# A change to a kernel

A Trainium2 kernel in Tile for eight cores. Each change is traced through the code before it is run; then its result is given, and at the end why.

## The inputs

From the reference program:

~~~python
D_MODEL = 1024
BATCH = 1
SEQ = 256
DEPTH = 2
CTX_LEN = 256
GRID_W = 64
ROPE_DIM = 32
ROPE_BASE = 10000.0
DA_HEADS = 6
DA_QK = ROPE_DIM
DA_V = 2 * DA_QK
NA_HEADS = 6
NA_DIM = 64
NA_KH = 8
NA_KW = 16
MLA_HEADS = 4
MLA_Q_RANK = 256
MLA_KV_RANK = 128
MLA_NOPE = 64
MLA_ROPE = ROPE_DIM
MLA_V = 64
MIX_WIDTH = DA_HEADS * DA_V + NA_HEADS * NA_DIM + MLA_HEADS * MLA_V
SPLITS = (DA_HEADS * 2 * DA_QK, DA_HEADS * 2 * DA_QK, DA_HEADS * DA_V,
          NA_HEADS * NA_DIM, NA_HEADS * NA_DIM, NA_HEADS * NA_DIM,
          MLA_Q_RANK, MLA_KV_RANK, MLA_ROPE)
W_IN_COLS = sum(SPLITS)
SPLIT_POINTS = tuple(int(v) for v in np.cumsum(SPLITS)[:-1])
DA_SCALE = DA_QK ** -0.5
NA_SCALE = NA_DIM ** -0.5
MLA_SCALE = (MLA_NOPE + MLA_ROPE) ** -0.5
D_FF = 2816
CONV_W = 3
Q_BLOCK = 128
LN_EPS = 1e-6
NEG_INF = -1e30
DEEPNORM_ALPHA = (2 * DEPTH) ** 0.25
DEEPNORM_BETA = (8 * DEPTH) ** -0.25
kernel_name = "hybrid_diffmla_natten_convffn_dit"
~~~

The reference program's inputs, by name, type and shape, before any split over the cores:

~~~text
x: bfloat16 [1, 256, 1024]
c: bfloat16 [1, 1024]
ctx: bfloat16 [1, 256, 1024]
c_ctx: bfloat16 [1024]
w_ada: bfloat16 [2, 1024, 6144]
b_ada: bfloat16 [2, 6144]
w_in: bfloat16 [2, 1024, 2720]
lam_q1: bfloat16 [2, 32]
lam_k1: bfloat16 [2, 32]
lam_q2: bfloat16 [2, 32]
lam_k2: bfloat16 [2, 32]
diff_norm_w: bfloat16 [2, 64]
na_rpb: bfloat16 [2, 6, 15, 31]
mla_q_norm_w: bfloat16 [2, 256]
mla_kv_norm_w: bfloat16 [2, 128]
w_uq: bfloat16 [2, 256, 384]
w_ukv: bfloat16 [2, 128, 512]
w_out: bfloat16 [2, 1024, 1024]
ln1_g: bfloat16 [2, 1024]
ln1_b: bfloat16 [2, 1024]
w_up: bfloat16 [2, 1024, 5632]
conv_w: bfloat16 [2, 3, 5632]
conv_b: bfloat16 [2, 5632]
w_down: bfloat16 [2, 2816, 1024]
ln2_g: bfloat16 [2, 1024]
ln2_b: bfloat16 [2, 1024]
~~~

## The kernel

This version passes the check below. Parts that the changes do not touch are left out, as marked.

~~~python
import math
import numpy as np
import ml_dtypes
import concourse.bass as bass
from concourse import mybir
A = mybir.AluOpType
AF = mybir.ActivationFunctionType
AX = mybir.AxisListType
BF = mybir.dt.bfloat16
H = mybir.dt.float16
FR = mybir.dt.float32r
F32 = mybir.dt.float32
ALL = ("core_a", "core_b", "hbm")
GROUPS = [list(range(8))]
L = 2
ALPHA = (2 * L) ** 0.25
EPS = 1e-6
DA_SCALE = 32 ** -0.5
MLA_SCALE = 96 ** -0.5
def input_shard_spec():
    return {
        "x": (None, ALL, None),
# ... lines 23 to 29 left out
    ident = np.eye(128)
# ... lines 31 to 36 left out
    perm = np.zeros((128, 128))
# ... lines 38 to 73 left out
def kernel(tc, ins, outs):
# ... lines 75 to 80 left out
    pid = nc.partition_id()
# ... lines 82 to 84 left out
    V, S, G, P, SY = nc.vector, nc.scalar, nc.gpsimd, nc.tensor, nc.sync
    with tc.sbuf_pool(name="sb", bufs=1) as sb, tc.psum_pool(name="ps", bufs=8) as pp:
        cnt = [0]
        def T(shape, dt, name, **kw):
            cnt[0] += 1
            return sb.tile(shape, dt, name=f"{name}_{cnt[0]}", **kw)
        def PS(dt=F32, cols=512):
            cnt[0] += 1
            return pp.tile([128, cols], dt, name=f"ps_{cnt[0]}", tag="b")
# ... lines 94 to 97 left out
        SY.dma_start(out=blkt[:], in_=cf_d[:, 576:704])
        blk = blkt[:]
        cb = T([128, 512], BF, "cb")
        SY.dma_start(out=cb[:], in_=cb_d[:, :])
        ident, rot, perm, ones = (cb[:, i * 128:(i + 1) * 128] for i in range(4))
# ... lines 103 to 108 left out
        wada, win, wout, wup, wdn = {}, {}, {}, {}, {}
        def load_ada(l):
            wada[l] = T([128, 8, 768], BF, "wada", tag="wada", bufs=1)
            src = ins["w_ada"][l].rearrange("(k p) c -> p k c", p=128)
            for h in range(4):
                SY.dma_start(out=wada[l][:, 2 * h:2 * h + 2, :], in_=src[:, 2 * h:2 * h + 2, :])
# ... lines 115 to 118 left out
        brow = T([12, 128], BF, "brow")
        S.dma_start(out=brow[:], in_=ins["b_ada"].rearrange("l (i p) -> (l i) p", p=128))
        bsel = T([12, 48], BF, "bsel")
        S.dma_start(out=bsel[:], in_=z_d[0:12, 127:175])
        wuq, wuqr, wukv, gcat, wml = {}, {}, {}, {}, {}
        rp0 = T([32, L, 15], BF, "rp0")
        rp = T([32, 2, L, 2, 4], BF, "rp")
# ... lines 126 to 129 left out
        pair = nc.s_assert_within(is_7, 0, 1)
        def load_attn(l):
            w = ins["w_in"][l]
            wml[l] = T([128, 8, 448], BF, "wml")
            SY.dma_start(out=wml[l][:, :, 0:416], in_=w[:, 2304:2720].rearrange("(k p) c -> p k c", p=128))
            gcat[l] = T([128, 3], BF, "gcat")
            SY.dma_start(out=gcat[l][:, 0:2], in_=ins["mla_q_norm_w"][l, :].rearrange("(k p) -> p k", p=128))
            SY.dma_start(out=gcat[l][:, 2:3], in_=ins["mla_kv_norm_w"][l, :].unsqueeze(1))
            win[l] = T([128, 8, 384], BF, "win")
            for dst, seg in enumerate((0, 3, 1, 4, 2, 5)):
                SY.dma_start(out=win[l][:, :, dst * 64:dst * 64 + 64], in_=w[:, bass.ds(head * 64 + seg * 384, 64)].rearrange("(k p) c -> p k c", p=128))
            wuq[l] = T([128, 2, 192], BF, "wuq")
            wukv[l] = T([128, 256], BF, "wukv")
            SY.dma_start(out=wuq[l][:], in_=ins["w_uq"][l, :, bass.ds(pair * 192, 192)].rearrange("(k p) c -> p k c", p=128))
            SY.dma_start(out=wukv[l][:], in_=ins["w_ukv"][l, :, bass.ds(pair * 256, 256)])
        def rot_cols(l):
            src = wml[l][:, :, 384:416].rearrange("p k (x h d) -> p k x h d", h=2, d=8)
            dst = wml[l][:, :, 416:448].rearrange("p k (x h d) -> p k x h d", h=2, d=8)
            G.tensor_scalar(out=dst[:, :, :, 0, :], in0=src[:, :, :, 1, :], scalar1=-1.0, scalar2=None, op0=A.mult)
            G.tensor_copy(out=dst[:, :, :, 1, :], in_=src[:, :, :, 0, :])
            wuqr[l] = T([128, 2, 2, 32], BF, "wuqr")
            for c in range(2):
                src = wuq[l][:, c, :].rearrange("p (a m) -> p a m", a=2)[:, :, 64:96].rearrange("p a (x h d) -> p a x h d", h=2, d=8)
                dst = wuqr[l][:, c].rearrange("p a (x h d) -> p a x h d", h=2, d=8)
                G.tensor_scalar(out=dst[:, :, :, 0, :], in0=src[:, :, :, 1, :], scalar1=-1.0, scalar2=None, op0=A.mult)
                G.tensor_copy(out=dst[:, :, :, 1, :], in_=src[:, :, :, 0, :])
        load_attn(0)
        SY.dma_start(out=zc[:], in_=z_d[:, 0:127])
        for ll in range(L):
            SY.dma_start(out=rp0[0:31, ll, :], in_=ins["na_rpb"][ll, bass.ds(head, 1), :, :].rearrange("o r d -> d (o r)"))
        lamt = T([128, 4, L, 32], BF, "lamt")
# ... lines 161 to 163 left out
        SY.dma_start(out=dnw[:], in_=ins["diff_norm_w"][:, :].rearrange("l d -> d l"))
        lnp, conv = {}, {}
        def load_ln(l, nms):
            for nm in nms:
                t = T([128, 256], BF, nm)
                SY.dma_start(out=t[:], in_=ins[nm][l].rearrange("(j f) -> j f", f=256).unsqueeze(1).broadcast_to([4, 32, 256]))
                lnp[l, nm] = t
        def load_out(l):
            wout[l] = T([128, 8, 1024], BF, "wout", tag="wout", bufs=1)
            src = ins["w_out"][l]
            SY.dma_start(out=wout[l][0:64, 0:6, :], in_=src[0:384, :].rearrange("(r p) c -> p r c", p=64))
            SY.dma_start(out=wout[l][64:128, 0:6, :], in_=src[384:768, :].rearrange("(r p) c -> p r c", p=64))
            SY.dma_start(out=wout[l][:, 6:8, :], in_=src[768:1024, :].rearrange("(r p) c -> p r c", p=128))
        def load_conv(l):
            conv[l] = T([4, 704], BF, "conv")
            SY.dma_start(out=conv[l][0:3, :].rearrange("p (h c) -> p h c", h=2), in_=ins["conv_w"][l].rearrange("r (h c) -> r h c", h=2)[:, :, bass.ds(pid * 352, 352)])
            SY.dma_start(out=conv[l][3:4, :].rearrange("p (h c) -> p h c", h=2), in_=ins["conv_b"][l:l + 1].rearrange("r (h c) -> r h c", h=2)[:, :, bass.ds(pid * 352, 352)])
        def load_ffn(l):
            wup[l] = T([128, 8, 704], BF, "wup", tag="wup", bufs=1)
            for h in range(2):
                SY.dma_start(out=wup[l][:, :, h * 352:h * 352 + 352],
                             in_=ins["w_up"][l, :, bass.ds(pid * 352 + h * 2816, 352)].rearrange("(k p) c -> p k c", p=128))
            wdn[l] = T([128, 3, 1024], BF, "wdn", tag="wdn", bufs=1)
            SY.dma_start(out=wdn[l][:, 0:2, :], in_=ins["w_down"][l, 0:256, :].rearrange("(k p) c -> p k c", p=128))
            SY.dma_start(out=wdn[l][0:96, 2, :], in_=ins["w_down"][l, 256:352, :])
        load_conv(0)
        load_conv(1)
        SY.dma_start(out=cf[:], in_=cf_d[:, 0:576])
# ... lines 192 to 194 left out
        V.tensor_copy(out=idh[:], in_=ident)
        idf = T([128, 128], F32, "idf")
        V.tensor_copy(out=idf[:], in_=ident)
# ... lines 198 to 209 left out
        V.tensor_copy(out=blkr[:], in_=blk)
        sel = T([128, 32], F32, "sel")
        V.tensor_scalar(out=sel[:], in0=blk[:, 0:32], scalar1=1024.0, scalar2=None, op0=A.mult)
        lsnd = {}
# ... lines 214 to 217 left out
        V.tensor_scalar(out=nblk[:], in0=blk, scalar1=-1.0, scalar2=None, op0=A.mult)
# ... lines 219 to 222 left out
        kall = T([128, 2, 512], H, "kall")
        kal2 = T([128, 2, 512], H, "kal2")
# ... lines 225 to 230 left out
        V.tensor_scalar(out=chf[:], in0=pc[:, 0:16], scalar1=0.5, scalar2=None, op0=A.mult)
        silf = T([128, 16], F32, "silf")
        V.scalar_tensor_tensor(out=silf[:], in0=cth[:], scalar=1.0, in1=chf[:], op0=A.add, op1=A.mult)
        sil = T([128, 2, 2, 8], H, "sil")
        sv = silf[:].rearrange("p (c k) -> p c k", c=2)
        V.tensor_copy(out=sil[:, :, 0, :], in_=sv)
        V.tensor_tensor(out=sil[:, :, 1, :], in0=sv, in1=sil[:, :, 0, :], op=A.subtract)
        ada, adab = {}, {}
        def ada_layer(l):
            pa = PS()
            P.matmul(pa[:, 0:24], lhsT=brow[:, :], rhs=bsel[:, l * 24:l * 24 + 24], start=True, stop=False)
            for i in range(6):
                o = pa[:, 4 * i:4 * i + 4]
                for k in range(8):
                    P.matmul(o, lhsT=wada[l][:, k, i * 128:i * 128 + 128], rhs=sil[:, :, :, k].rearrange("p c h -> p (c h)"), start=False, stop=(i == 5 and k == 7))
            snd = T([128, 12], F32, "adas")
            V.tensor_reduce(out=snd[:], in_=pa[:, 0:24].rearrange("p (a h) -> p a h", h=2), op=A.add, axis=AX.X)
            rcv = T([128, 8, 12], F32, "adar")
            with tc.collective(replica_groups=GROUPS, shared_outs=[rcv[:]], sems=1, stream="a") as cc:
                inc = cc.remote_dma_broadcast_einops(rcv[:], snd[:], remote_sem=cc.sems[0], repeat="R p f -> S p R f")
                cc.wait_inc(cc.sems[0], inc, acquire=[rcv[:]])
            a = T([128, 48, 2], F32, "ada")
            V.tensor_copy(out=a[:].rearrange("p g c -> p (g c)"), in_=rcv[:].rearrange("p r f -> p (r f)"))
            for v in (1, 4):
                V.tensor_scalar(out=a[:, v * 8:v * 8 + 8, :], in0=a[:, v * 8:v * 8 + 8, :], scalar1=1.0, scalar2=None, op0=A.add)
            ab = T([128, 48, 2], H, "adab")
            V.tensor_copy(out=ab[:], in_=a[:])
            ada[l], adab[l] = a, ab
        gate = {}
        def make_gate(l, v, s):
            pg = PS()
            ci = 0 if s == "x" else 1
            for k in range(8):
                j, h = k // 2, k % 2
                P.matmul(pg[j * 32:j * 32 + 32, h * 128:h * 128 + 128],
                         lhsT=adab[l][:, v * 8 + k, ci:ci + 1].to_broadcast([128, 32]), rhs=ident, start=True, stop=True)
            g = T([128, 256], BF, "gate")
            S.copy(out=g[:], in_=pg[:, 0:256])
            gate[l, v, s] = g
        def together(*gens):
            gens = list(gens)
            while gens:
                for g in list(gens):
                    try:
                        next(g)
                    except StopIteration:
                        gens.remove(g)
# ... lines 278 to 287 left out
        def norm_T(z, mean, rstd):
# ... lines 289 to 291 left out
            for h in range(2):
                P.transpose(pt[:, h * 128:h * 128 + 128], n[:, h * 128:h * 128 + 128], idf[:])
            return pt
        def ag(snd, stream, name):
            rcv = T([128, 8, 256], BF, name, tag="yr", bufs=1)
            with tc.collective(replica_groups=GROUPS, shared_outs=[rcv[:]], sems=1, stream=stream) as cc:
                inc = cc.remote_dma_broadcast_einops(rcv[:], snd[:], remote_sem=cc.sems[0], repeat="R p f -> S p R f")
                cc.wait_inc(cc.sems[0], inc, acquire=[rcv[:]])
            return rcv
        def agk(snd, stream, name, nk=8):
            rcv = T([128, nk, 8, 32], H, name, tag=name, bufs=3 if name == "hT" else 2)
            with tc.collective(replica_groups=GROUPS, shared_outs=[rcv[:]], sems=1, stream=stream) as cc:
                inc = cc.remote_dma_broadcast_einops(rcv[:], snd[:].rearrange("p (k t) -> p k t", t=32), remote_sem=cc.sems[0], repeat="R p k t -> S p k R t")
                cc.wait_inc(cc.sems[0], inc, acquire=[rcv[:]])
            return rcv[:].rearrange("p k r t -> p k (r t)")
        def vecs(l, v, s):
            ci = 0 if s == "x" else 1
            a = ada[l][:, v * 8:v * 8 + 8, ci]
            return a.rearrange("p (j h) -> p h j", h=2)
        def mod_send(pt, l, vsh, s, stream, lo):
            sc = vecs(l, vsh + 1, s).unsqueeze(3).broadcast_to([128, 2, 4, 32])
            sh = vecs(l, vsh, s).unsqueeze(3).broadcast_to([128, 2, 4, 32])
            t = T([128, 2, 4, 32], F32, "modt", tag="modt", bufs=2)
            V.tensor_tensor(out=t[:], in0=pt[:, 0:256].rearrange("p (h j t) -> p h j t", h=2, j=4), in1=sc, op=A.mult)
            if not lo:
                h = T([128, 256], H, "hsnd")
                V.tensor_tensor(out=h[:].rearrange("p (h j t) -> p h j t", h=2, j=4), in0=t[:], in1=sh, op=A.add)
                hT[s] = agk(h, stream, "hT")
                return
            V.tensor_tensor(out=t[:], in0=t[:], in1=sh, op=A.add)
            tf = t[:].rearrange("p h j t -> p (h j t)")
            h = T([128, 256], H, "hsnd")
            V.tensor_copy(out=h[:], in_=tf)
            hl = T([128, 256], H, "hlsnd")
            hT[s] = agk(h, stream, "hT")
            V.tensor_tensor(out=hl[:], in0=tf, in1=h[:], op=A.subtract)
            hsl[s] = (h, hl)
        hsl = {}
        def latents(l, s):
            h, hl = hsl[s]
            pl = PS()
            for step in range(4):
                hx, half = (h, hl)[step // 2], step % 2
                for g in range(4):
                    i = half * 4 + g
                    P.matmul(pl[g * 32:g * 32 + 32, 0:448], lhsT=hx[:, i * 32:i * 32 + 32], rhs=wml[l][:, 2 * g + half, :], start=(step == 0), stop=(step == 3))
            yield
            pr = T([128, 384], FR, "partr", tag="partr", bufs=1)
            S.copy(out=pr[:], in_=pl[:, 0:384])
            part = T([128, 448], F32, "part", tag="part", bufs=2)
            V.tensor_copy(out=part[:], in_=pl[:, 0:448])
            p2 = PS()
            P.matmul(p2[:, 0:384], lhsT=blkr[:], rhs=pr[:], start=True, stop=True)
            yield
            ss = T([128, 2], F32, "lss", tag="lss", bufs=2)
            sq = T([128, 256], F32, "lsq", tag="pt1", bufs=3)
            S.activation(out=sq[:], in_=p2[:, 0:256], func=AF.Square, scale=1024.0 / 16.0, accum_out=ss[:, 0:1])
            S.activation(out=sq[:, 0:128], in_=p2[:, 256:384], func=AF.Square, scale=1024.0 / math.sqrt(128.0), accum_out=ss[:, 1:2])
            rs = T([128, 2], F32, "rs", tag="rs", bufs=4)
            V.tensor_scalar(out=ss[:], in0=ss[:], scalar1=EPS, scalar2=None, op0=A.add)
            G.tensor_tensor(out=rs[:], in0=ss[:], in1=mhalf[:], op=A.pow)
            yield
            D = T([128, 2, 32], F32, "lD", tag="lD", bufs=2)
            V.tensor_tensor(out=D[:], in0=sel[:].unsqueeze(1).broadcast_to([128, 2, 32]), in1=rs[:].unsqueeze(2).broadcast_to([128, 2, 32]), op=A.mult)
            pq = PS()
            for c in range(2 if s == "x" else 1):
                P.matmul(pq[64:96, 96 + c * 32:128 + c * 32], lhsT=part[:, 384 + c * 32:416 + c * 32], rhs=sel[:], start=True, stop=True)
            for c in range(3):
                P.matmul(pq[:, c * 32:c * 32 + 32], lhsT=part[:, c * 128:c * 128 + 128], rhs=D[:, c // 2, :], start=True, stop=True)
            yield
            t = lsnd[s]
            cs = T([128, 3, 32], F32, "lcs", tag="lcs", bufs=2)
            V.tensor_tensor(out=cs[:], in0=pq[:, 0:96].rearrange("p (c t) -> p c t", c=3), in1=gcat[l][:].unsqueeze(2).broadcast_to([128, 3, 32]), op=A.mult)
            if s == "x":
                kk = T([128, 2, 32], F32, "lkk", tag="lkk", bufs=2)
                V.tensor_tensor(out=kk[64:96], in0=pq[64:96, 96:160].rearrange("p (c t) -> p c t", c=2), in1=csown[64:96], op=A.mult)
                V.tensor_copy(out=t[:, 0:3, :], in_=cs[:])
                V.tensor_tensor(out=t[64:96, 6, :], in0=kk[64:96, 0, :], in1=kk[64:96, 1, :], op=A.add)
            else:
                V.tensor_copy(out=t[:, 0:3, :], in_=cs[:])
                V.tensor_copy(out=t[64:96, 6, :], in_=pq[64:96, 96:128])
            S.copy(out=t[96:128, 6, :], in_=t[64:96, 6, :])
            V.tensor_tensor(out=t[:, 3:6, :], in0=cs[:], in1=t[:, 0:3, :], op=A.subtract)
            hL[s] = agk(t[:].rearrange("p k t -> p (k t)"), s + "l", "hL", 7)
            yield
        KK = [(h, j) for h in range(2) for j in range(4)]
        hT, hL = {}, {}
        pts = {}
        def norm0(s):
# ... lines 381 to 387 left out
            pts[s] = norm_T(xraw[s][:], mean, rstd)
            yield
        together(norm0("c"), norm0("x"))
        rot_cols(0)
        ada_layer(0)
        for s in "cx":
            mod_send(pts[s], 0, 0, s, s, True)
        together(latents(0, "c"), latents(0, "x"))
        gt = T([1, 8], H, "gt")
        gd = SY.dma_start(out=gt[0:1, 0:8], in_=hL["x"][0:1, 0, 0:8])
        with tc.issue_after(gd.ins):
            load_out(0)
            load_ln(0, ("ln1_g", "ln1_b"))
            load_ffn(0)
            load_ln(0, ("ln2_g", "ln2_b"))
            load_ada(1)
            load_attn(1)
            load_ln(1, ("ln1_g", "ln1_b", "ln2_g", "ln2_b"))
        lprod = T([128, 2, L, 32], F32, "lprod")
        V.tensor_tensor(out=lprod[:, 0], in0=lamt[:, 0], in1=lamt[:, 1], op=A.mult)
        V.tensor_tensor(out=lprod[:, 1], in0=lamt[:, 2], in1=lamt[:, 3], op=A.mult)
        lsum = T([128, 2, L], F32, "lsum")
        V.tensor_reduce(out=lsum[:], in_=lprod[:], op=A.add, axis=AX.X)
        lexp = T([128, 2, L], F32, "lexp")
        S.activation(out=lexp[:], in_=lsum[:], func=AF.Exp)
        nlam = T([128, L], F32, "nlam")
        V.tensor_tensor(out=nlam[:], in0=lexp[:, 1, :], in1=lexp[:, 0, :], op=A.subtract)
# ... lines 415 to 420 left out
        CH = [(0, 128), (128, 128), (256, 96)]
        dg, cvb = {}, {}
        def conv_prep(l):
            pcv = PS()
            for i, (o, n) in enumerate(CH):
                for h in range(2):
                    c = (i * 2 + h) * 4
                    P.matmul(pcv[0:n, c:c + 4], lhsT=conv[l][0:4, h * 352 + o:h * 352 + o + n], rhs=ident[0:4, 0:4], start=True, stop=True)
            cw = T([128, 6, 4], F32, "cw")
            V.memset(cw[:], 0.0)
            V.tensor_copy(out=cw[:, 0:4, :], in_=pcv[:, 0:16].rearrange("p (a b) -> p a b", b=4))
            V.tensor_copy(out=cw[0:96, 4:6, :], in_=pcv[0:96, 16:24].rearrange("p (a b) -> p a b", b=4))
            hb = T([128, 6], F32, "hb")
            V.tensor_scalar(out=hb[:], in0=cw[:, :, 3], scalar1=0.5, scalar2=None, op0=A.mult)
            cvb[l] = (cw, hb)
            d = T([128, 6, 3, 128], BF, "dg")
            for i in range(6):
                for t in range(3):
                    V.tensor_scalar(out=d[:, i, t, :], in0=ident, scalar1=cw[:, i, t:t + 1], scalar2=None, op0=A.mult)
            dg[l] = d
        def units(qks, nk, scale, biases):
            return [dict(qk=qk, nk=nk, scale=sc, bias=b) for qk, sc, b in zip(qks, scale, biases)]
        def scores(u):
            qk, nk, bias = u["qk"], u["nk"], u["bias"]
            dm = T([128, 2, 128], FR, "dm", tag="dm", bufs=4)
            n2 = len(qk) - 1
            ms = []
            for qt in range(2):
                ps = PS()
                for n, (q, k) in enumerate(qk):
                    P.matmul(ps[:, 0:nk], lhsT=q[:, qt * 128:qt * 128 + 128], rhs=k[:, 0:nk], start=(n == 0), stop=(n == n2 and bias is None))
                if bias is not None:
                    P.matmul(ps[:, 256:512], lhsT=ident, rhs=bias[:, qt, :], start=False, stop=True)
                m = T([128, 1], F32, "m", tag="m", bufs=8)
                V.tensor_reduce(out=m[:], in_=ps[:, 0:nk], op=A.max, axis=AX.X)
                ms.append(m)
            for qt in range(2):
                V.tensor_scalar(out=dm[:, qt, :], in0=ident, scalar1=ms[qt][:], scalar2=-1.0, op0=A.mult, op1=A.mult)
            u["dm"] = dm
# ... lines 460 to 475 left out
        def values(u, po, i, vs):
            nt = u["nk"] // 128
            for qt in range(2):
                for kt in range(nt):
                    P.matmul(po[:, qt, i, 0:65], lhsT=u["pt"][:, kt, qt * 128:qt * 128 + 128], rhs=va[:, kt, vs, 0:65], start=(kt == 0), stop=(kt == nt - 1))
        def to_mix(mt, mix, scale):
            pt = PS(H)
            for qt in range(2):
# ... lines 484 to 486 left out
            else:
                V.tensor_scalar(out=mix[:], in0=pt[:, 0:256], scalar1=scale, scalar2=None, op0=A.mult)
        def run_units(us, vss):
            po = PS()
            pv = po[:, 0:2 * len(us) * 66].rearrange("p (q u d) -> p q u d", q=2, d=66)
# ... lines 492 to 500 left out
        def rhs_of(h, i):
            return h[:, i, :]
        def proj_a(l, s, want_q):
            h = hT[s]
            w = win[l]
            ks = 256 if s == "x" else 0
            pqk = PS()
            if want_q:
                for i, (hh, j) in enumerate(KK):
                    P.matmul(pqk[:, 0:256], lhsT=w[:, 2 * j + hh, 0:128], rhs=rhs_of(h, i), start=(i == 0), stop=(i == 7))
            for i, (hh, j) in enumerate(KK):
                P.matmul(pqk[:, 256:512], lhsT=w[:, 2 * j + hh, 128:256], rhs=rhs_of(h, i), start=(i == 0), stop=(i == 7))
            pv = PS()
            for tt in range(2):
                for i, (hh, j) in enumerate(KK):
                    P.matmul(pv[:, tt * 128:tt * 128 + 128], lhsT=h[:, i, tt * 128:tt * 128 + 128],
                             rhs=w[:, 2 * j + hh, 256:384], start=(i == 0), stop=(i == 7))
            pvv = pv[:, 0:256].rearrange("p (a b) -> p a b", a=2)
            kt0 = ks // 128
            S.copy(out=va[:, kt0:kt0 + 2, :, 0:64], in_=pvv.rearrange("p a (u d) -> p a u d", u=2))
            if s == "c":
                V.tensor_copy(out=kall[:, 0, 0:256], in_=pqk[:, 256:512])
                if want_q:
                    S.copy(out=qz[s, 0][0:32, :], in_=pqk[0:32, 0:256])
                    V.tensor_copy(out=qz[s, 1][32:64, :], in_=pqk[32:64, 0:256])
                    S.activation(out=qz[s, 2][64:128, :], in_=pqk[64:128, 0:256], func=AF.Copy, scale=0.125)
            else:
                raw = T([64, 512], H, "raw", tag="raw", bufs=1)
                S.copy(out=raw[:], in_=pqk[0:64, :])
                S.activation(out=qz[s, 2][64:128, :], in_=pqk[64:128, 0:256], func=AF.Copy, scale=0.125)
                S.copy(out=kall[64:128, 0, 256:512], in_=pqk[64:128, 256:512])
                pr = PS()
                P.matmul(pr[0:64, :], lhsT=rot[0:64, 0:64], rhs=raw[:], start=True, stop=True)
                t1 = T([64, 512], F32, "t1", tag="t1", bufs=1)
                t2 = T([64, 512], F32, "t2", tag="t2", bufs=1)
                c2 = cos[0:64, :].unsqueeze(1).broadcast_to([64, 2, 256])
                s2 = sin[0:64, :].unsqueeze(1).broadcast_to([64, 2, 256])
                V.tensor_tensor(out=t1[:].rearrange("p (a b) -> p a b", a=2), in0=pqk[0:64, :].rearrange("p (a b) -> p a b", a=2), in1=c2, op=A.mult)
                V.tensor_tensor(out=t2[:].rearrange("p (a b) -> p a b", a=2), in0=pr[0:64, :].rearrange("p (a b) -> p a b", a=2), in1=s2, op=A.mult)
                V.tensor_tensor(out=qz[s, 0][0:32, :], in0=t1[0:32, 0:256], in1=t2[0:32, 0:256], op=A.add)
                V.tensor_tensor(out=qz[s, 1][32:64, :], in0=t1[32:64, 0:256], in1=t2[32:64, 0:256], op=A.add)
                V.tensor_tensor(out=kall[0:64, 0, 256:512], in0=t1[:, 256:512], in1=t2[:, 256:512], op=A.add)
        def scores_a(l, s):
            nk = 512 if s == "x" else 256
            k = kall[:, 0, :]
            us = units([[(qz[s, i][:], k)] for i in range(3)], nk, (DA_SCALE, DA_SCALE, 1.0),
                       (None, None, Bt[:, l] if s == "x" else None))
            for u in us:
                scores(u)
            return us
        def finish_a(l, us, mix):
            pv, rec = run_units(us, (0, 0, 1))
            V.tensor_scalar(out=rec[:, :, 1], in0=rec[:, :, 1], scalar1=nlam[:, l:l + 1], scalar2=None, op0=A.mult)
            a = T([128, 2, 2, 64], F32, "a1", tag="a1", bufs=2)
            V.tensor_tensor(out=a[:], in0=pv[:, :, 0:2, 0:64], in1=rec[:, :, 0:2].unsqueeze(3).broadcast_to([128, 2, 2, 64]), op=A.mult)
            d = T([128, 2, 64], F32, "a2", tag="a2", bufs=2)
            V.tensor_tensor(out=d[:], in0=a[:, :, 0, :], in1=a[:, :, 1, :], op=A.add)
            sq = T([128, 2, 64], F32, "sqa", tag="sqa", bufs=1)
            ss = T([128, 2], F32, "ssa", tag="ssa", bufs=2)
            for qt in range(2):
                S.activation(out=sq[:, qt, :], in_=d[:, qt, :], func=AF.Square, scale=0.125, accum_out=ss[:, qt:qt + 1])
            mt = T([128, 2, 128], H, "mt", tag="mt", bufs=2)
            V.tensor_tensor(out=mt[:, :, 64:128], in0=pv[:, :, 2, 0:64], in1=rec[:, :, 2:3].broadcast_to([128, 2, 64]), op=A.mult)
            rs = T([128, 2], F32, "rs", tag="rs", bufs=4)
            V.tensor_scalar(out=ss[:], in0=ss[:], scalar1=EPS, scalar2=None, op0=A.add)
            G.tensor_tensor(out=rs[:], in0=ss[:], in1=mhalf[:], op=A.pow)
            V.tensor_tensor(out=mt[:, :, 0:64], in0=d[:], in1=rs[:].unsqueeze(2).broadcast_to([128, 2, 64]), op=A.mult)
            to_mix(mt, mix, dnf[:, l:l + 1])
        def split2(dst_hi, dst_lo, src):
            S.copy(out=dst_hi, in_=src)
            V.tensor_tensor(out=dst_lo, in0=src, in1=dst_hi, op=A.subtract)
        def proj_b(l, s, want_q):
            lat = hL[s]
            ks = 256 if s == "x" else 0
            pkn = PS()
            for a in range(2):
                for n in range(2):
                    P.matmul(pkn[0:64, a * 256:a * 256 + 256], lhsT=wukv[l][:, a * 128:a * 128 + 64], rhs=lat[:, 2 + 3 * n, :], start=(n == 0), stop=(n == 1))
            if want_q:
                pqh = PS()
                for a in range(2):
                    for n in range(2):
                        for c in range(2):
                            P.matmul(pqh[0:96, a * 256:a * 256 + 256], lhsT=wuq[l][:, c, a * 96:a * 96 + 96], rhs=lat[:, c + 3 * n, :],
                                     start=(n == 0 and c == 0), stop=(n == 1 and c == 1))
                if s == "x":
                    pqr = PS()
                    for a in range(2):
                        for n in range(2):
                            for c in range(2):
                                P.matmul(pqr[64:96, a * 256:a * 256 + 256], lhsT=wuqr[l][:, c, a, :], rhs=lat[:, c + 3 * n, :],
                                         start=(n == 0 and c == 0), stop=(n == 1 and c == 1))
            pv = PS()
            wv = wukv[l][:].rearrange("p (a b) -> p a b", a=2)[:, :, 64:128]
            for tt in range(2):
                P.matmul(pv[:, tt * 128:tt * 128 + 128], lhsT=lat[:, 2, tt * 128:tt * 128 + 128], rhs=wv, start=True, stop=True)
            pk2 = pkn[0:64, :].rearrange("p (a b) -> p a b", a=2)
            split2(kall[0:64, :, ks:ks + 256], kal2[0:64, :, ks:ks + 256], pk2)
            G.tensor_copy(out=kall[64:128, :, ks:ks + 256], in_=kall[0:64, :, ks:ks + 256])
            G.tensor_copy(out=kal2[64:128, :, ks:ks + 256], in_=lat[64:128, 6:7, :].broadcast_to([64, 2, 256]))
            pvv = pv[:, 0:256].rearrange("p (a b) -> p a b", a=2)
            kt0 = ks // 128
            if want_q:
                q1 = T([128, 2, 256], H, "q1", tag="q1", bufs=2)
                q2 = T([128, 2, 256], H, "q2", tag="q2", bufs=2)
                pq2 = pqh[:, :].rearrange("p (a b) -> p a b", a=2)
                if s == "c":
                    split2(q2[64:96], q2[96:128], pq2[64:96])
                else:
                    t1 = T([128, 2, 256], F32, "t1b", tag="t1", bufs=1)
                    t2 = T([128, 2, 256], F32, "t2b", tag="t2", bufs=1)
                    c2 = cos[64:96, :].unsqueeze(1).broadcast_to([32, 2, 256])
                    s2 = sin[64:96, :].unsqueeze(1).broadcast_to([32, 2, 256])
                    V.tensor_tensor(out=t1[64:96], in0=pq2[64:96], in1=c2, op=A.mult)
                    V.tensor_tensor(out=t2[64:96], in0=pqr[64:96, :].rearrange("p (a b) -> p a b", a=2), in1=s2, op=A.mult)
                    V.tensor_tensor(out=t1[64:96], in0=t1[64:96], in1=t2[64:96], op=A.add)
                    split2(q2[64:96], q2[96:128], t1[64:96])
                split2(q1[0:64], q1[64:128], pq2[0:64])
                G.tensor_copy(out=q2[0:64], in_=q1[0:64])
            S.copy(out=va[:, kt0:kt0 + 2, :, 0:64], in_=pvv.rearrange("p a (u d) -> p a u d", u=2))
            if want_q:
                return q1, q2
        def scores_b(l, s, qs):
            nk = 512 if s == "x" else 256
            us = units([[(qs[0][:, a, :], kall[:, a, :]), (qs[1][:, a, :], kal2[:, a, :])] for a in range(2)], nk, (MLA_SCALE,) * 2, (None,) * 2)
            for u in us:
                scores(u)
            return us
        def finish_b(l, us, mix):
            pv, rec = run_units(us, (0, 1))
            mt = T([128, 2, 128], H, "mt", tag="mt", bufs=2)
            V.tensor_tensor(out=mt[:].rearrange("p q (u d) -> p q u d", u=2), in0=pv[:, :, :, 0:64], in1=rec[:].unsqueeze(3).broadcast_to([128, 2, 2, 64]), op=A.mult)
            to_mix(mt, mix, None)
        def prep_a():
            for rq in range(2):
                for qt in range(2):
                    r0 = 7 - (2 * qt + rq)
                    V.tensor_copy(out=rp[0:31, rq, :, qt, :], in_=rp0[0:31, :, r0:r0 + 4])
            for hf in range(2):
                pb = PS()
                for c in range(32):
                    ck = hf * 32 + c
                    for rq in range(2):
                        P.matmul(pb[rq * 64:rq * 64 + 64, c * 16:c * 16 + 16], lhsT=zc[0:31, 63 - ck:127 - ck],
                                 rhs=rp[0:31, rq].rearrange("p l q r -> p (l q r)"), start=True, stop=True)
                o = Bt[:].rearrange("p l q (r c) -> p (l q r) c", c=64)[:, :, hf * 32:hf * 32 + 32]
                V.tensor_tensor(out=o, in0=pb[:, :].rearrange("p (c s) -> p s c", s=16),
                                in1=mask[:, hf * 32:hf * 32 + 32].unsqueeze(1).broadcast_to([128, 16, 32]), op=A.add)
        def post(l, nm, py, s, xin, out_d):
            g, lg, lb = gate[l, 2 if nm == "ln1" else 5, s], lnp[l, nm + "_g"], lnp[l, nm + "_b"]
            t = T([128, 256], F32, "pt1", tag="pt1", bufs=3)
            V.tensor_tensor(out=t[:], in0=py, in1=g[:], op=A.mult)
            z = T([128, 256], F32, "pz", tag="pz", bufs=3)
            st = T([128, 4], F32, "pst")
            V.scalar_tensor_tensor(out=z[:], in0=xin, scalar=ALPHA, in1=t[:], op0=A.mult, op1=A.add, accum_out=st[:, 0:1])
            S.activation(out=t[:], in_=z[:], func=AF.Square, accum_out=st[:, 1:2])
            yield
            mean, rstd = ln_stats(st)
            V.scalar_tensor_tensor(out=z[:], in0=z[:], scalar=mean, in1=lg[:], op0=A.subtract, op1=A.mult)
            yield
            xo = T([128, 256], F32, "xo", tag="xo", bufs=4)
            V.scalar_tensor_tensor(out=xo[:], in0=z[:], scalar=rstd, in1=lb[:], op0=A.mult, op1=A.add, accum_out=st[:, 2:3])
            out_d[s] = xo
            if nm == "ln2" and l == L - 1:
                return
            S.activation(out=t[:], in_=xo[:], func=AF.Square, accum_out=st[:, 3:4])
            yield
            mean, rstd = ln_stats(st[:, 2:4])
            yield
            pt = norm_T(xo[:], mean, rstd)
            yield
            if nm == "ln1":
                mod_send(pt, l, 3, s, s, False)
            else:
                mod_send(pt, l + 1, 0, s, s, True)
                yield
                yield from latents(l + 1, s)
            yield
        def out_proj(l, s, mix):
            rcv = T([128, 8, 32], H, "mixr")
            with tc.collective(replica_groups=GROUPS, shared_outs=[rcv[:]], sems=1, stream=s) as cc:
                inc = cc.remote_dma_broadcast_einops(rcv[:], mix[:].rearrange("p (s t) -> p s t", t=32), remote_sem=cc.sems[0], rearrange="R p S f -> S p R f")
                cc.wait_inc(cc.sems[0], inc, acquire=[rcv[:]])
            py = PS()
            for r in range(8):
                for j in range(4):
                    P.matmul(py[j * 32:j * 32 + 32, 0:256], lhsT=rcv[:, r, :], rhs=wout[l][:, r, j * 256:j * 256 + 256], start=(r == 0), stop=(r == 7))
            return py
        def ffn(l, s):
            h = hT[s]
            cw, hb = cvb[l]
            hid = T([128, 3, 2, 128], H, "hid", tag="hid", bufs=2)
            for i, (o, n) in enumerate(CH):
                pu = PS()
                for gv in range(2):
                    for ii, (hh, j) in enumerate(KK):
                        c = gv * 352 + o
                        P.matmul(pu[0:n, gv * 256:gv * 256 + 256], lhsT=wup[l][:, 2 * j + hh, c:c + n], rhs=rhs_of(h, ii), start=(ii == 0), stop=(ii == 7))
                u = T([128, 2, 256], H, "u", tag="u", bufs=3)
                V.tensor_copy(out=u[0:n].rearrange("p a b -> p (a b)"), in_=pu[0:n, :])
                pc2 = PS()
                for gv in range(2):
                    D = dg[l][0:n, 2 * i + gv, :, 0:n]
                    b = gv * 256
                    P.matmul(pc2[0:n, b:b + 256], lhsT=D[:, 1, :], rhs=u[0:n, gv, :], start=True, stop=False)
                    P.matmul(pc2[0:n, b + 1:b + 256], lhsT=D[:, 0, :], rhs=u[0:n, gv, 0:255], start=False, stop=False)
                    P.matmul(pc2[0:n, b:b + 255], lhsT=D[:, 2, :], rhs=u[0:n, gv, 1:256], start=False, stop=True)
                th = T([128, 256], F32, "th", tag="th", bufs=2)
                gb = T([128, 256], F32, "gb", tag="gb", bufs=2)
                S.activation(out=th[0:n, :], in_=pc2[0:n, 0:256], func=AF.Tanh, scale=0.5, bias=hb[0:n, 2 * i:2 * i + 1])
                S.activation(out=gb[0:n, :], in_=pc2[0:n, 0:256], func=AF.Identity, scale=0.5, bias=hb[0:n, 2 * i:2 * i + 1])
                V.scalar_tensor_tensor(out=gb[0:n, :], in0=th[0:n, :], scalar=1.0, in1=gb[0:n, :], op0=A.add, op1=A.mult)
                for b in range(2):
                    V.scalar_tensor_tensor(out=hid[0:n, i, b, :].rearrange("p (r t) -> p r t", t=16),
                                           in0=pc2[0:n, 256:512].rearrange("p (r t) -> p r t", t=32)[:, :, b * 16:b * 16 + 16],
                                           scalar=cw[0:n, 2 * i + 1, 3:4],
                                           in1=gb[0:n, :].rearrange("p (r t) -> p r t", t=32)[:, :, b * 16:b * 16 + 16], op0=A.add, op1=A.mult)
            ysnd = T([128, 2, 1024], H, "ysnd", tag="ysnd", bufs=1)
            for b in range(2):
                for hf in range(2):
                    py = PS()
                    for i, (o, n) in enumerate(CH):
                        P.matmul(py[:, :], lhsT=hid[0:n, i, b, :], rhs=wdn[l][0:n, i, hf * 512:hf * 512 + 512], start=(i == 0), stop=(i == 2))
                    if hf == 0:
                        S.copy(out=ysnd[:, b, 0:512], in_=py[:, :])
                    else:
                        V.tensor_copy(out=ysnd[:, b, 512:1024], in_=py[:, :])
            rcv = T([128, 8, 256], H, "yr", tag="yr", bufs=1)
            with tc.collective(replica_groups=GROUPS, shared_outs=[rcv[:]], sems=1, stream=s) as cc:
                inc = cc.remote_dma_broadcast_einops(rcv[:], ysnd[:].rearrange("p a b -> p (a b)"), remote_sem=cc.sems[0],
                                                     rearrange="R (S t) (c f) -> S (t c) R f", sizes=dict(c=8, f=256, t=16))
                cc.wait_inc(cc.sems[0], inc, acquire=[rcv[:]])
            ps = PS()
            for r in range(8):
                P.matmul(ps[:, 0:256], lhsT=perm, rhs=rcv[:, r, :], start=(r == 0), stop=(r == 7))
            return ps
        res = {s: xraw[s] for s in "xc"}
        for l in range(L):
            streams = "cx" if l == 0 else "x"
            mix = {s: T([128, 256], H, "mix") for s in streams}
            if l == 0:
                conv_prep(0)
                for s in "cx":
                    make_gate(0, 2, s)
                prep_a()
            with tc.If(pid < 6) as arm:
                if l == 0:
                    proj_a(l, "c", True)
                    uc = scores_a(l, "c")
                    proj_a(l, "x", True)
                    finish_a(l, uc, mix["c"])
                else:
                    proj_a(l, "c", False)
                    proj_a(l, "x", True)
                finish_a(l, scores_a(l, "x"), mix["x"])
            with arm.Else():
                if l == 0:
                    qc = proj_b(l, "c", True)
                    uc = scores_b(l, "c", qc)
                    qs = proj_b(l, "x", True)
                    finish_b(l, uc, mix["c"])
                else:
                    proj_b(l, "c", False)
                    qs = proj_b(l, "x", True)
                finish_b(l, scores_b(l, "x", qs), mix["x"])
            if l == 0:
                for s in "cx":
                    make_gate(0, 5, s)
                ada_layer(1)
                conv_prep(1)
                make_gate(1, 2, "x")
                make_gate(1, 5, "x")
                rot_cols(1)
                load_out(1)
                load_ffn(1)
            x1 = {}
            py = {s: out_proj(l, s, mix[s]) for s in streams}
            together(*[post(l, "ln1", py[s][:, 0:256], s, res[s][:], x1) for s in streams])
            nres = {}
            for s in streams:
                ps = ffn(l, s)
                for _ in post(l, "ln2", ps[:, 0:256], s, x1[s][:], nres):
                    pass
            res = nres
        fin = T([128, 256], BF, "fin")
        V.tensor_copy(out=fin[:], in_=res["x"][:])
        fr = ag(fin, "x", "fr")
        for j in range(4):
            SY.dma_start(out=out[0, :, j * 256:j * 256 + 256].rearrange("(r t) f -> t r f", t=32), in_=fr[j * 32:j * 32 + 32])
~~~

## The check

Each version is built for the chip and then run in the instruction-level simulator with its race detector on. The run must end, and the outputs must be finite and agree with the reference within bounds. A version can fail by a data race, a semaphore race, a deadlock, NaN or inf, wrong values, a read of memory that it has not written, or a refusal by the build. The simulator fills memory that was never written with NaN and refuses most reads of bytes that still belong to an earlier tile. Tile gives a tile its slot at its first write; tiles of one tag take their slots in the order in which the code first writes them, while other ready work may be reordered; a deadlock over slots is found when the kernel is built. The race detector takes semaphore waits and drains, with what follows from them, as order. Queue order serves between TensorE's matmuls and transposes, except in the row-tile case below; on another engine it does not order a compute instruction's write after an earlier compute instruction's read, whatever the distance. It also counts as data races, when nothing orders them, two engines on one PSUM bank and 32-partition quadrant, reads included; two matmuls from different row tiles of one tiling mode into one bank and quadrant; and two Pool instructions in which different Q7 cores both read or both write the same 16 partitions, the cores being counted from each operand's start partition. A wait on an engine's compute instruction covers its earlier compute instructions. Most reads of SBUF or PSUM bytes last written under another tensor's name are refused, padding included.

## Change 1, to the kernel above

~~~diff
--- before.py
+++ after.py
@@ -145,7 +145,7 @@
         def rot_cols(l):
             src = wml[l][:, :, 384:416].rearrange("p k (x h d) -> p k x h d", h=2, d=8)
             dst = wml[l][:, :, 416:448].rearrange("p k (x h d) -> p k x h d", h=2, d=8)
-            G.tensor_scalar(out=dst[:, :, :, 0, :], in0=src[:, :, :, 1, :], scalar1=-1.0, scalar2=None, op0=A.mult)
+            pin(G.tensor_scalar(out=dst[:, :, :, 0, :], in0=src[:, :, :, 1, :], scalar1=-1.0, scalar2=None, op0=A.mult))
             G.tensor_copy(out=dst[:, :, :, 1, :], in_=src[:, :, :, 0, :])
             wuqr[l] = T([128, 2, 2, 32], BF, "wuqr")
             for c in range(2):
@@ -238,7 +238,7 @@
         ada, adab = {}, {}
         def ada_layer(l):
             pa = PS()
-            P.matmul(pa[:, 0:24], lhsT=brow[:, :], rhs=bsel[:, l * 24:l * 24 + 24], start=True, stop=False)
+            (pin if l else id)(P.matmul(pa[:, 0:24], lhsT=brow[:, :], rhs=bsel[:, l * 24:l * 24 + 24], start=True, stop=False))
             for i in range(6):
                 o = pa[:, 4 * i:4 * i + 4]
                 for k in range(8):
@@ -262,11 +262,14 @@
             ci = 0 if s == "x" else 1
             for k in range(8):
                 j, h = k // 2, k % 2
-                P.matmul(pg[j * 32:j * 32 + 32, h * 128:h * 128 + 128],
-                         lhsT=adab[l][:, v * 8 + k, ci:ci + 1].to_broadcast([128, 32]), rhs=ident, start=True, stop=True)
+                m = P.matmul(pg[j * 32:j * 32 + 32, h * 128:h * 128 + 128],
+                             lhsT=adab[l][:, v * 8 + k, ci:ci + 1].to_broadcast([128, 32]), rhs=ident, start=True, stop=True)
+                if k == 0:
+                    pin(m)
             g = T([128, 256], BF, "gate")
             S.copy(out=g[:], in_=pg[:, 0:256])
             gate[l, v, s] = g
+        pin = tc.keep_in_program_order
         def together(*gens):
             gens = list(gens)
             while gens:
@@ -293,7 +296,7 @@
                 P.transpose(pt[:, h * 128:h * 128 + 128], n[:, h * 128:h * 128 + 128], idf[:])
             return pt
         def ag(snd, stream, name):
-            rcv = T([128, 8, 256], BF, name, tag="yr", bufs=1)
+            rcv = T([128, 8, 256], BF, name, tag="hL", bufs=2)
             with tc.collective(replica_groups=GROUPS, shared_outs=[rcv[:]], sems=1, stream=stream) as cc:
                 inc = cc.remote_dma_broadcast_einops(rcv[:], snd[:], remote_sem=cc.sems[0], repeat="R p f -> S p R f")
                 cc.wait_inc(cc.sems[0], inc, acquire=[rcv[:]])
@@ -372,8 +375,9 @@
                 V.tensor_copy(out=t[64:96, 6, :], in_=pq[64:96, 96:128])
             S.copy(out=t[96:128, 6, :], in_=t[64:96, 6, :])
             V.tensor_tensor(out=t[:, 3:6, :], in0=cs[:], in1=t[:, 0:3, :], op=A.subtract)
-            hL[s] = agk(t[:].rearrange("p k t -> p (k t)"), s + "l", "hL", 7)
-            yield
+            yield
+        def send_latents(s):
+            hL[s] = agk(lsnd[s][:].rearrange("p k t -> p (k t)"), s + "l", "hL", 7)
         KK = [(h, j) for h in range(2) for j in range(4)]
         hT, hL = {}, {}
         pts = {}
@@ -392,19 +396,19 @@
         ada_layer(0)
         for s in "cx":
             mod_send(pts[s], 0, 0, s, s, True)
-        together(latents(0, "c"), latents(0, "x"))
-        gt = T([1, 8], H, "gt")
-        gd = SY.dma_start(out=gt[0:1, 0:8], in_=hL["x"][0:1, 0, 0:8])
-        with tc.issue_after(gd.ins):
-            load_out(0)
-            load_ln(0, ("ln1_g", "ln1_b"))
-            load_ffn(0)
-            load_ln(0, ("ln2_g", "ln2_b"))
-            load_ada(1)
-            load_attn(1)
-            load_ln(1, ("ln1_g", "ln1_b", "ln2_g", "ln2_b"))
+        def load_rest():
+            gt = T([1, 8], H, "gt")
+            gd = SY.dma_start(out=gt[0:1, 0:8], in_=hL["x"][0:1, 0, 0:8])
+            with tc.issue_after(gd.ins):
+                load_out(0)
+                load_ln(0, ("ln1_g", "ln1_b"))
+                load_ffn(0)
+                load_ln(0, ("ln2_g", "ln2_b"))
+                load_ada(1)
+                load_attn(1)
+                load_ln(1, ("ln1_g", "ln1_b", "ln2_g", "ln2_b"))
         lprod = T([128, 2, L, 32], F32, "lprod")
-        V.tensor_tensor(out=lprod[:, 0], in0=lamt[:, 0], in1=lamt[:, 1], op=A.mult)
+        pin(V.tensor_tensor(out=lprod[:, 0], in0=lamt[:, 0], in1=lamt[:, 1], op=A.mult))
         V.tensor_tensor(out=lprod[:, 1], in0=lamt[:, 2], in1=lamt[:, 3], op=A.mult)
         lsum = T([128, 2, L], F32, "lsum")
         V.tensor_reduce(out=lsum[:], in_=lprod[:], op=A.add, axis=AX.X)
@@ -427,7 +431,7 @@
                     c = (i * 2 + h) * 4
                     P.matmul(pcv[0:n, c:c + 4], lhsT=conv[l][0:4, h * 352 + o:h * 352 + o + n], rhs=ident[0:4, 0:4], start=True, stop=True)
             cw = T([128, 6, 4], F32, "cw")
-            V.memset(cw[:], 0.0)
+            pin(V.memset(cw[:], 0.0))
             V.tensor_copy(out=cw[:, 0:4, :], in_=pcv[:, 0:16].rearrange("p (a b) -> p a b", b=4))
             V.tensor_copy(out=cw[0:96, 4:6, :], in_=pcv[0:96, 16:24].rearrange("p (a b) -> p a b", b=4))
             hb = T([128, 6], F32, "hb")
@@ -441,7 +445,7 @@
         def units(qks, nk, scale, biases):
             return [dict(qk=qk, nk=nk, scale=sc, bias=b) for qk, sc, b in zip(qks, scale, biases)]
         def scores(u):
-            qk, nk, bias = u["qk"], u["nk"], u["bias"]
+            qk, nk, bias = u["qk"][:1], u["nk"], u["bias"]
             dm = T([128, 2, 128], FR, "dm", tag="dm", bufs=4)
             n2 = len(qk) - 1
             ms = []
@@ -551,7 +555,7 @@
         def finish_a(l, us, mix):
             pv, rec = run_units(us, (0, 0, 1))
             V.tensor_scalar(out=rec[:, :, 1], in0=rec[:, :, 1], scalar1=nlam[:, l:l + 1], scalar2=None, op0=A.mult)
-            a = T([128, 2, 2, 64], F32, "a1", tag="a1", bufs=2)
+            a = T([128, 2, 2, 64], F32, "a1", tag="a1", bufs=1)
             V.tensor_tensor(out=a[:], in0=pv[:, :, 0:2, 0:64], in1=rec[:, :, 0:2].unsqueeze(3).broadcast_to([128, 2, 2, 64]), op=A.mult)
             d = T([128, 2, 64], F32, "a2", tag="a2", bufs=2)
             V.tensor_tensor(out=d[:], in0=a[:, :, 0, :], in1=a[:, :, 1, :], op=A.add)
@@ -595,9 +599,9 @@
             for tt in range(2):
                 P.matmul(pv[:, tt * 128:tt * 128 + 128], lhsT=lat[:, 2, tt * 128:tt * 128 + 128], rhs=wv, start=True, stop=True)
             pk2 = pkn[0:64, :].rearrange("p (a b) -> p a b", a=2)
-            split2(kall[0:64, :, ks:ks + 256], kal2[0:64, :, ks:ks + 256], pk2)
-            G.tensor_copy(out=kall[64:128, :, ks:ks + 256], in_=kall[0:64, :, ks:ks + 256])
-            G.tensor_copy(out=kal2[64:128, :, ks:ks + 256], in_=lat[64:128, 6:7, :].broadcast_to([64, 2, 256]))
+            split2(kall[0:64, :, ks:ks + 256], kal2[64:128, :, ks:ks + 256], pk2)
+            G.tensor_copy(out=kal2[0:64, :, ks:ks + 256], in_=kall[0:64, :, ks:ks + 256])
+            G.tensor_copy(out=kall[64:128, :, ks:ks + 256], in_=lat[64:128, 6:7, :].broadcast_to([64, 2, 256]))
             pvv = pv[:, 0:256].rearrange("p (a b) -> p a b", a=2)
             kt0 = ks // 128
             if want_q:
@@ -605,7 +609,7 @@
                 q2 = T([128, 2, 256], H, "q2", tag="q2", bufs=2)
                 pq2 = pqh[:, :].rearrange("p (a b) -> p a b", a=2)
                 if s == "c":
-                    split2(q2[64:96], q2[96:128], pq2[64:96])
+                    split2(q1[64:96], q1[96:128], pq2[64:96])
                 else:
                     t1 = T([128, 2, 256], F32, "t1b", tag="t1", bufs=1)
                     t2 = T([128, 2, 256], F32, "t2b", tag="t2", bufs=1)
@@ -614,9 +618,9 @@
                     V.tensor_tensor(out=t1[64:96], in0=pq2[64:96], in1=c2, op=A.mult)
                     V.tensor_tensor(out=t2[64:96], in0=pqr[64:96, :].rearrange("p (a b) -> p a b", a=2), in1=s2, op=A.mult)
                     V.tensor_tensor(out=t1[64:96], in0=t1[64:96], in1=t2[64:96], op=A.add)
-                    split2(q2[64:96], q2[96:128], t1[64:96])
-                split2(q1[0:64], q1[64:128], pq2[0:64])
-                G.tensor_copy(out=q2[0:64], in_=q1[0:64])
+                    split2(q1[64:96], q1[96:128], t1[64:96])
+                split2(q1[0:64], q2[0:64], pq2[0:64])
+                G.tensor_copy(out=q2[64:128], in_=q1[0:64])
             S.copy(out=va[:, kt0:kt0 + 2, :, 0:64], in_=pvv.rearrange("p a (u d) -> p a u d", u=2))
             if want_q:
                 return q1, q2
@@ -635,7 +639,7 @@
             for rq in range(2):
                 for qt in range(2):
                     r0 = 7 - (2 * qt + rq)
-                    V.tensor_copy(out=rp[0:31, rq, :, qt, :], in_=rp0[0:31, :, r0:r0 + 4])
+                    pin(V.tensor_copy(out=rp[0:31, rq, :, qt, :], in_=rp0[0:31, :, r0:r0 + 4]))
             for hf in range(2):
                 pb = PS()
                 for c in range(32):
@@ -673,8 +677,6 @@
                 mod_send(pt, l, 3, s, s, False)
             else:
                 mod_send(pt, l + 1, 0, s, s, True)
-                yield
-                yield from latents(l + 1, s)
             yield
         def out_proj(l, s, mix):
             rcv = T([128, 8, 32], H, "mixr")
@@ -715,7 +717,7 @@
                                            in0=pc2[0:n, 256:512].rearrange("p (r t) -> p r t", t=32)[:, :, b * 16:b * 16 + 16],
                                            scalar=cw[0:n, 2 * i + 1, 3:4],
                                            in1=gb[0:n, :].rearrange("p (r t) -> p r t", t=32)[:, :, b * 16:b * 16 + 16], op0=A.add, op1=A.mult)
-            ysnd = T([128, 2, 1024], H, "ysnd", tag="ysnd", bufs=1)
+            ysnd = T([128, 2, 1024], H, "ysnd", tag="ysnd", bufs=2)
             for b in range(2):
                 for hf in range(2):
                     py = PS()
@@ -725,62 +727,63 @@
                         S.copy(out=ysnd[:, b, 0:512], in_=py[:, :])
                     else:
                         V.tensor_copy(out=ysnd[:, b, 512:1024], in_=py[:, :])
-            rcv = T([128, 8, 256], H, "yr", tag="yr", bufs=1)
+            rcv = T([128, 8, 256], H, "yr", tag="hL", bufs=2)
             with tc.collective(replica_groups=GROUPS, shared_outs=[rcv[:]], sems=1, stream=s) as cc:
                 inc = cc.remote_dma_broadcast_einops(rcv[:], ysnd[:].rearrange("p a b -> p (a b)"), remote_sem=cc.sems[0],
                                                      rearrange="R (S t) (c f) -> S (t c) R f", sizes=dict(c=8, f=256, t=16))
                 cc.wait_inc(cc.sems[0], inc, acquire=[rcv[:]])
+            return rcv
+        def ffn_sum(rcv):
             ps = PS()
             for r in range(8):
-                P.matmul(ps[:, 0:256], lhsT=perm, rhs=rcv[:, r, :], start=(r == 0), stop=(r == 7))
+                m = P.matmul(ps[:, 0:256], lhsT=perm, rhs=rcv[:, r, :], start=(r == 0), stop=(r == 7))
+                if r == 0:
+                    pin(m)
             return ps
         res = {s: xraw[s] for s in "xc"}
         for l in range(L):
             streams = "cx" if l == 0 else "x"
             mix = {s: T([128, 256], H, "mix") for s in streams}
+            with tc.If(pid < 6) as arm:
+                together(latents(l, "c"), latents(l, "x"))
+                proj_a(l, "c", l == 0)
+                proj_a(l, "x", True)
+            with arm.Else():
+                together(latents(l, "c"), latents(l, "x"))
+            for s in "cx":
+                send_latents(s)
             if l == 0:
+                load_rest()
+                prep_a()
                 conv_prep(0)
-                for s in "cx":
-                    make_gate(0, 2, s)
-                prep_a()
+                for v in (2, 5):
+                    for s in "cx":
+                        make_gate(0, v, s)
             with tc.If(pid < 6) as arm:
-                if l == 0:
-                    proj_a(l, "c", True)
-                    uc = scores_a(l, "c")
-                    proj_a(l, "x", True)
-                    finish_a(l, uc, mix["c"])
-                else:
-                    proj_a(l, "c", False)
-                    proj_a(l, "x", True)
-                finish_a(l, scores_a(l, "x"), mix["x"])
+                us = {s: scores_a(l, s) for s in streams}
+                for s in streams:
+                    finish_a(l, us[s], mix[s])
             with arm.Else():
-                if l == 0:
-                    qc = proj_b(l, "c", True)
-                    uc = scores_b(l, "c", qc)
-                    qs = proj_b(l, "x", True)
-                    finish_b(l, uc, mix["c"])
-                else:
-                    proj_b(l, "c", False)
-                    qs = proj_b(l, "x", True)
-                finish_b(l, scores_b(l, "x", qs), mix["x"])
-            if l == 0:
-                for s in "cx":
-                    make_gate(0, 5, s)
-                ada_layer(1)
-                conv_prep(1)
-                make_gate(1, 2, "x")
-                make_gate(1, 5, "x")
-                rot_cols(1)
-                load_out(1)
-                load_ffn(1)
+                qs = {s: proj_b(l, s, s in streams) for s in "cx"}
+                us = {s: scores_b(l, s, qs[s]) for s in streams}
+                for s in streams:
+                    finish_b(l, us[s], mix[s])
             x1 = {}
             py = {s: out_proj(l, s, mix[s]) for s in streams}
             together(*[post(l, "ln1", py[s][:, 0:256], s, res[s][:], x1) for s in streams])
+            if l == 0:
+                load_out(1)
+                load_ffn(1)
+            rcv = {s: ffn(l, s) for s in streams}
+            if l == 0:
+                ada_layer(1)
+                conv_prep(1)
+                for v in (2, 5):
+                    make_gate(1, v, "x")
+                rot_cols(1)
             nres = {}
-            for s in streams:
-                ps = ffn(l, s)
-                for _ in post(l, "ln2", ps[:, 0:256], s, x1[s][:], nres):
-                    pass
+            ps = {s: ffn_sum(rcv[s]) for s in streams}
+            together(*[post(l, "ln2", ps[s][:, 0:256], s, x1[s][:], nres) for s in streams])
             res = nres
         fin = T([128, 256], BF, "fin")
         V.tensor_copy(out=fin[:], in_=res["x"][:])
~~~

### Trace

1. The hunks in order.
- `rot_cols`, `ada_layer`, `make_gate`, `lprod`, `cw` memset, `rp` copies: one instruction each goes through `pin = tc.keep_in_program_order`.
- `ag`: `rcv` moves from tag "yr" to tag "hL", bufs=2.
- `latents` ends without its collective; new `send_latents(s)` does the `agk` into tag "hL".
- `load_rest()` wraps the weight loads behind `gd`.
- `scores`: uses `u["qk"][:1]`.
- `finish_a`: "a1" bufs 2 to 1.
- `proj_b`: the halves of `kall`, `kal2`, `q1`, `q2` are rearranged.
- `post`: no latents at the end.
- `ffn`: "ysnd" bufs 1 to 2, `rcv` under "hL", returns `rcv`; new `ffn_sum`.
- Main loop: a first `If` holds latents and `proj_a`; collectives follow; a second `If` holds scores and finish; layer-1 preparation moves behind `ffn`.

2. Names. `pin` is assigned in the kernel's scope before the first call of `rot_cols(0)` or `ada_layer(0)`, so the closures find it. In `ada_layer(0)` the chosen function is `id`, harmless. What `keep_in_program_order` does inside the builder is not printed. Taken as its name says, each pinned instruction follows earlier-written work. Every pinned input is produced earlier in the code: `adab` by `ada_layer`, `rcv` by `ffn`, `wml` by `load_attn`.

3. Space. Tag "yr" was [8,256] of 2 bytes, 4096 B. Tag "hL" was 7·8·32·2 = 3584 B, twice 7168 B. Together 11264 B. Now "hL" is 2·4096 = 8192 B: minus 3072. "ysnd" adds 2·1024·2 = 4096. "a1" drops 2·2·64·4 = 1024. The net is 0 B. `latents` is now traced in both arms, but all its tiles carry tags (partr, part, lss, pt1, rs, lD, lcs, lkk), so no untagged tile is added.

4. Slots of "hL". First writes in order: hL c0, hL x0, yr c, yr x, hL c1, hL x1, yr x of layer 1, fr. Does any wait for a later reader? yr c needs hL c0, read last in `proj_b(0,"c")`; yr x needs hL x0, read by `gd` and `proj_b`; hL c1 needs yr c, read in `ffn_sum`; yr x of layer 1 needs hL c1, read in the second `If`; fr needs hL x1. Each reader precedes the waiter in the code. Each slot's new tile is fully written over what is read: the yr pattern covers 16·8 = 128 partitions and 8·256 columns, and `agk` covers 7·8·32.

5. Does `scores` lose the MLA term? `ps` now holds only `q1·kall`. Its only use here is `V.tensor_reduce(... op=A.max)`, then `dm` = diag(-m). `probs` is left out, but `u["qk"]` itself keeps both pairs, and softmax does not change when every key of a row is shifted by the same amount. The rearranged halves fit this: `q1` = [q_hi | rope_hi | rope_lo], `kall` = [k_hi | rope key on 64:128]; `q2` = [q_lo | q_hi], `kal2` = [k_hi | k_lo]. The sum over both pairs is q_hi·k_hi + rope·k_rope + q_lo·k_hi + q_hi·k_lo, the same four products as before. The first pair now includes rope, so m differs from the true maximum only by low-half terms. With one pair, `n2` = 0, so start and stop both hold when `bias` is None, and the bias matmul stops the group otherwise.

6. Operands in `proj_b`. `split2(kall[0:64], kal2[64:128], pk2)`: VectorE has one PSUM input and one SBUF input from partition 0, output at 64; only one PSUM tensor input, as the Trainium skill requires. `split2(q1[64:96], q1[96:128], t1[64:96])` has two SBUF inputs in one quadrant. The Pool copies write `kal2[0:64]` from `kall[0:64]`, `kall[64:128]` from `lat[64:128]`, `q2[64:128]` from `q1[0:64]`; counted from start partitions, core k handles the k-th 16 rows each time, and no pair among them puts different cores on the same bytes. All are SBUF operands. Every row of q1, q2, kall and kal2 is written before the scores: 0:64, 64:96, 96:128 for q1; 0:64 and 64:128 for the others.

7. `dm` has bufs=4. Question: does `us = {s: scores_a(l, s) for s in streams}` deadlock? Layer 0 makes six: c0 c1 c2 x0 x1 x2. The fifth, x1, needs c0's slot, whose reader lies in `finish_a` of c, later in the code. Test what blocks that reader. Its PSUM tiles come after x2's `ps` tiles under tag "b". Those are freed by the reduces into `m` tiles 9 to 12; with bufs=8, m9 to m12 need m1 to m4, freed when dm c0 and c1 are written. So x1 and x2 reach their reduces without any `dm` of their own, the banks free, and c's probabilities use dm 1 to 3, already written. Work that is ready may pass the waiting VectorE write of dm 5. Then dm 5 and 6 take the slots of c0 and c1. `finish_a` of x follows. No cycle closes in the printed lines; the bodies of `probs` and `run_units` are not visible. The other arm makes 2 + 2 = 4, and q1, q2 with bufs=2 hold c and x.

8. PSUM, 8 banks. First `If`: pl, p2, pq of two streams, each read before the next stage; then pqk, pv, pr. Between ffn and post: pa, pcv, two pg, two `ps`, at most six, all with readers that need no later bank until freed. `py` of both streams is as in the earlier version.

9. Moved reads. `latents(1)` needs `wml[1]` with columns 416:448: `load_attn(1)` is in `load_rest`, and `rot_cols(1)` runs at the end of layer 0. `mod_send(pt, 1, ...)` in `post` needs `ada[1]`: `ada_layer(1)` precedes `ffn_sum`. `hsl` is set by `mod_send` before both uses. `gate[0,5,s]` is made before the second `If`, `Bt` by `prep_a`, `nlam` before the loop. `load_rest` reads `hL["x"]` after `send_latents`.

10. `load_ffn(1)` stands before `ffn(0)` in the code while "wup" and "wdn" have one slot. Their first writes wait for `ffn(0)`, which uses `wup[0]` and needs none of these loads; SyncE has nothing that `ffn(0)` needs behind them, since `load_rest` was written before. `wada[1]` waits only for `ada_layer(0)`.

11. Collectives. None sits inside an arm: `send_latents` is outside both. All cores issue the same ones per stream in the same order. `lsnd` is rewritten in layer 1 after layer 0's send, a tracked dependency. hT bufs=3: tile 4 needs tile 1 (`proj_a` c), 5 needs 2, 6 needs 3 (`ffn` c), 7 needs 4; all earlier.

12. Other shared tags: "xo" 4 slots, fifth waits for x1 c, read in ln2 of c. "pt1" holds two tiles of two streams in `post`, with latents no longer among them. "a1" with one slot: c's tile is read by `d` before x's is written.

13. Weighing. Nothing followed to a failure. The riskiest new access is the fifth `dm` with four slots; what closes it is that c's units own dm 1 to 3, that m9 to m12 take the slots of m1 to m4, and that the `ps` tiles of x1, x2 drain without their own `dm`. Next is the hi-only maximum, closed by the shift being common to a row. What remains open is the unseen `probs` and the pin call. The forecast is a pass.

Verdict before the run: it passes the check (chance of passing: 82 in 100).

### Result

The version passed the check.

## Why change 1 passed

A near version deadlocked:

~~~text
concourse.bass_interp.DeadlockException: Deadlock detected!
Tile yr_355_1775 (needed by I-1776, InstRemoteDMABroadcastHostgenTriggerAnt from kernel.py::731) is waiting for a slot of tag 'yr' of pool 'sb' (bufs=1); all of that tag's slots are held by yr_333_1649.
If the tiles on a line above must be live at the same time, raise bufs= for their tag or give some of them another tag.
Core 0, ins I-1778, InstRemoteDMABroadcastHostgenTriggerAnt from kernel.py::732 deadlocked waiting for instruction I-1776, InstRemoteDMABroadcastHostgenTriggerAnt from kernel.py::731 to complete in instruction I-1778
[cut]
~~~

From that version to this one:

~~~diff
--- before.py
+++ after.py
@@ -297,5 +297,5 @@
             return pt
         def ag(snd, stream, name):
-            rcv = T([128, 8, 256], BF, name, tag="yr", bufs=1)
+            rcv = T([128, 8, 256], BF, name, tag="hL", bufs=2)
             with tc.collective(replica_groups=GROUPS, shared_outs=[rcv[:]], sems=1, stream=stream) as cc:
                 inc = cc.remote_dma_broadcast_einops(rcv[:], snd[:], remote_sem=cc.sems[0], repeat="R p f -> S p R f")
@@ -556,5 +556,5 @@
             pv, rec = run_units(us, (0, 0, 1))
             V.tensor_scalar(out=rec[:, :, 1], in0=rec[:, :, 1], scalar1=nlam[:, l:l + 1], scalar2=None, op0=A.mult)
-            a = T([128, 2, 2, 64], F32, "a1", tag="a1", bufs=2)
+            a = T([128, 2, 2, 64], F32, "a1", tag="a1", bufs=1)
             V.tensor_tensor(out=a[:], in0=pv[:, :, 0:2, 0:64], in1=rec[:, :, 0:2].unsqueeze(3).broadcast_to([128, 2, 2, 64]), op=A.mult)
             d = T([128, 2, 64], F32, "a2", tag="a2", bufs=2)
@@ -718,5 +718,5 @@
                                            scalar=cw[0:n, 2 * i + 1, 3:4],
                                            in1=gb[0:n, :].rearrange("p (r t) -> p r t", t=32)[:, :, b * 16:b * 16 + 16], op0=A.add, op1=A.mult)
-            ysnd = T([128, 2, 1024], H, "ysnd", tag="ysnd", bufs=1)
+            ysnd = T([128, 2, 1024], H, "ysnd", tag="ysnd", bufs=2)
             for b in range(2):
                 for hf in range(2):
@@ -728,5 +728,5 @@
                     else:
                         V.tensor_copy(out=ysnd[:, b, 512:1024], in_=py[:, :])
-            rcv = T([128, 8, 256], H, "yr", tag="yr", bufs=1)
+            rcv = T([128, 8, 256], H, "yr", tag="hL", bufs=2)
             with tc.collective(replica_groups=GROUPS, shared_outs=[rcv[:]], sems=1, stream=s) as cc:
                 inc = cc.remote_dma_broadcast_einops(rcv[:], ysnd[:].rearrange("p a b -> p (a b)"), remote_sem=cc.sems[0],
~~~

The change splits `ffn` from `ffn_sum`. `rcv = {s: ffn(l, s) for s in streams}` now receives both streams' results in layer 0, and only later do the `ffn_sum` matmuls read them, so in the written order two received tiles are live at once.

The line that keeps this right is `rcv = T([128, 8, 256], H, "yr", tag="hL", bufs=2)`. The tiles for c and x take the slots of layer 0's two `hL` tiles, whose readers (`gd` and `proj_b`) stand earlier in the code.

The near version kept tag "yr" with bufs=1. Its message says `yr_355_1775`, needed by I-1776, waits while `yr_333_1649` holds the only slot; the holder is stream c's tile, since one call of `ffn` makes 1 + 3·5 + 1 + 4 + 1 = 22 numbered tiles and 333 + 22 = 355, which makes the waiting tile stream x's. The two versions also differ in `bufs=` of "ysnd" and "a1", which the message does not name. Here `cc.wait_inc` executes nothing and holds no engine, and c's tile is released only once its readers in the first `ffn_sum` are done, written after `ada_layer(1)` and `make_gate` with their pinned matmuls. Part of the rest is likely: the pinned sum follows the gate matmuls, which need layer 1's ada collective; what ties that to the stuck x collective is not shown. Of the circle the message prints only the tile's wait and I-1778 waiting on I-1776, both from the collective in `ffn`; the remainder is cut.

The rule, that a tile waits for a free slot of its tag, comes from the message. The old kernel called `ffn`, with its sum inside, one stream at a time, so one slot served.

The trace in hindsight. Step 4 decided it: it lists the slots of "hL" in order and finds every reader ahead of its waiter. Step 13 ranks `dm` as riskiest, though the near version broke on the yr slot.

Step 10 is false in "`wada[1]` waits only for `ada_layer(0)`": `load_ada(1)` also stands under `tc.issue_after(gd.ins)`, so it is queued behind `gd`, which reads `hL["x"]`. Step 1 is too broad in "layer-1 preparation moves behind `ffn`": `load_out(1)` and `load_ffn(1)` stand before `ffn`, as step 10 itself says of `load_ffn(1)`.

The recounts hold: -3072 + 4096 - 1024 = 0 B; six `dm` tiles in four slots; twelve `m` tiles in eight.

Steps 5 and 7 rest on lines left out (what the trace calls `probs`, and most of `run_units`), step 2 on the meaning of `pin`. The pass settles these doubts for the simulator; no run on a chip is shown.

To carry over. When a receive is split from its reader so that several streams receive before any is read, count the live tiles per tag against bufs=, and check that each slot's previous reader does not stand, pinned, behind work that waits for the new tile.
